# A change to a kernel

A Trainium2 kernel in raw Bass. Each change is traced through the code before it is run; then its result is given, and at the end why.

## The inputs

From the reference program:

~~~python
D_MODEL = 1024
BATCH = 1
SEQ = 512
DEPTH = 1
DEC_BATCH = 1
DEC_SEQ = 64
PAST_LEN = 512
CHUNK = 64
SB_HEAD_DIM = 64
SB_HEADS = D_MODEL // 128
SB_WIDTH = SB_HEADS * SB_HEAD_DIM
SB_QBLOCK = 128
LRU_WIDTH = D_MODEL // 2
LRU_BLOCKS = 8
LRU_BLOCK_DIM = LRU_WIDTH // LRU_BLOCKS
LRU_C = 8.0
CONV_W = 4
SSM_INNER = D_MODEL // 2
SSM_HEAD_DIM = 64
SSM_HEADS = SSM_INNER // SSM_HEAD_DIM
SSM_GROUPS = 2
SSM_HPG = SSM_HEADS // SSM_GROUPS
SSM_STATE = 128
SSM_CONV_DIM = SSM_INNER + 2 * SSM_GROUPS * SSM_STATE
MIX_WIDTH = SB_WIDTH + LRU_WIDTH + SSM_INNER
N_BRANCH = 3
IN_SPLITS = (SB_WIDTH, 2 * SB_WIDTH, 3 * SB_WIDTH,
             3 * SB_WIDTH + LRU_WIDTH, 3 * SB_WIDTH + 2 * LRU_WIDTH,
             3 * SB_WIDTH + 2 * LRU_WIDTH + SSM_INNER,
             3 * SB_WIDTH + 2 * LRU_WIDTH + SSM_INNER + SSM_CONV_DIM)
IN_PROJ_WIDTH = IN_SPLITS[-1] + SSM_HEADS
N_EXPERT_GROUPS = 4
EXPERTS_PER_GROUP = 8
N_EXPERTS = N_EXPERT_GROUPS * EXPERTS_PER_GROUP
~~~

The reference program's inputs, by name, type and shape:

~~~text
x_prompt: float32 [1, 512, 1024]
x_sample: float32 [1, 64, 1024]
cache_sb_k: float32 [1, 1, 512, 8, 64]
cache_sb_v: float32 [1, 1, 512, 8, 64]
state_lru_conv: float32 [1, 1, 3, 512]
state_lru_h: float32 [1, 1, 512]
state_ssm_conv: float32 [1, 1, 3, 1024]
state_ssm_h: float32 [1, 1, 8, 64, 128]
g_mix: float32 [1, 1024]
w_in: float32 [1, 1024, 4104]
w_gate: float32 [1, 1024, 3072]
b_gate: float32 [1, 3072]
w_branch_out: float32 [1, 1536, 1024]
w_out: float32 [1, 1024, 1024]
lru_conv_w: float32 [1, 4, 512]
lru_conv_b: float32 [1, 512]
lru_w_a: float32 [1, 8, 64, 64]
lru_b_a: float32 [1, 512]
lru_w_x: float32 [1, 8, 64, 64]
lru_b_x: float32 [1, 512]
lru_lambda: float32 [1, 512]
ssm_conv_w: float32 [1, 4, 1024]
ssm_conv_b: float32 [1, 1024]
ssm_dt_bias: float32 [1, 8]
ssm_a_log: float32 [1, 8]
ssm_d: float32 [1, 8]
ssm_norm_g: float32 [1, 512]
g_ffn: float32 [1, 1024]
w_router_group: float32 [1, 1024, 4]
b_router_group: float32 [1, 4]
w_router_expert: float32 [1, 1024, 32]
b_router_expert: float32 [1, 32]
w_expert_gate: float32 [1, 32, 1024, 512]
w_expert_up: float32 [1, 32, 1024, 512]
w_expert_down: float32 [1, 32, 512, 1024]
g_final: float32 [1024]
~~~

## The kernel

This version passes the check below. Parts that the changes do not touch are left out, as marked.

~~~python
from contextlib import ExitStack
import concourse.bass as bass
from concourse import mybir
F32 = mybir.dt.float32
F32R = mybir.dt.float32r
I32 = mybir.dt.int32
U32 = mybir.dt.uint32
ALU = mybir.AluOpType
ACT = mybir.ActivationFunctionType
AXX = mybir.AxisListType.X
P = 128
D = 1024
SEQ = 512
DEC = 64
PAST = 512
T = SEQ + DEC
HALF = T // 2
KD = D // P
TT = [(t * P, P) for t in range(SEQ // P)] + [(SEQ, DEC)]
NT = len(TT)
# ... lines 21 to 23 left out
KB = SEQ // P
W = 512
# ... lines 26 to 33 left out
SAMP = SEQ + GAP
# ... lines 35 to 40 left out
NG = 4
EPG = 8
NE = NG * EPG
DE = D // 2
BLK = 64
NA = T * 2
OVB = NA // (BLK + 1) + 1
OVB += OVB % 2
EPAIRS = NE // 2
OPAIRS = OVB // 2
NPC = EPAIRS + OPAIRS
# ... lines 52 to 64 left out
ROUND = 12582912.0
# ... lines 66 to 79 left out
NSLOT = 4
ITEMS = [("v", c, t, 0, 0) for ts in ((0, 1), (2,), (3,), (4,)) for c in range(2) for t in ts]
# ... lines 82 to 101 left out
OUT0 = len(ITEMS)
for _t in range(NT):
    ITEMS += [("o", _t, q, UIX[("out", 256 * q)], 0) for q in range(4)]
DVE_KINDS = ("k", "b", "o")
# ... lines 106 to 116 left out
SLOT, BEFORE, ARRIVAL = {0: 0, 1: FIRST_SLOT, 2: FIRST_SLOT + 1}, {0: None, 1: None, 2: None}, {0: 1, 1: 1, 2: 1}
# ... lines 118 to 125 left out
        _s = min((0, 2), key=lambda s: max(_free[s], _free[s + 1]))
    elif _u in (26, 28, OUTU + 1, OUTU + 3):
        _s = SLOT[_u - 1] + 1
    else:
        _s = min(range(NSLOT), key=lambda s: _free[s])
# ... lines 131 to 145 left out
    _e = 1 if _it[0] in DVE_KINDS else 0
# ... lines 147 to 154 left out
def job(item, *what):
    JOBS.setdefault(item, []).append((what[0], what[1:]))
for _u in SPLITS:
    job(SPLIT_AT[_u], "split", _u)
for _t in range(2, NT):
# ... lines 160 to 169 left out
for _s in range(MIX1 - MIX0):
# ... lines 171 to 190 left out
for _t in range(NT):
# ... lines 192 to 197 left out
    _s = MIX1 + SSD0 + 8 * _c
# ... lines 199 to 203 left out
for _i, _s in enumerate((26, 28)):
    job(MIX1 + _s, "mix_split", 1, _i)
for _t, _s in enumerate((34, 40, 48, 56, 63)):
    job(MIX1 + _s, "mix_split", 2, _t)
for _c in range(KD):
    for _h in range(2):
        job(min(IDX[("b", _c, _h, 2)] + 2, OUT0), "merged_split", _c, _h)
# ... lines 211 to 223 stand in the diff
    del JOBS[_i]
def trunk_and_experts(nc, a, o):
    ctx = ExitStack()
    with ctx:
# ... lines 228 to 236 left out
        def take(n):
            cut[0] += n
            assert cut[0] <= ARENA, cut[0]
            return cut[0] - n
        def at(off, *dims):
            n = 1
            for d in dims:
                n *= d
            v = arena[:, off:off + n]
            if len(dims) == 2:
                v = v.rearrange("p (a b) -> p a b", a=dims[0])
            if len(dims) == 3:
                v = v.rearrange("p (a b c) -> p a b c", a=dims[0], b=dims[1])
            return v
        def region(name, off, n, dt=F32R):
            return nc.alloc_sbuf_tensor_at(name, [P, n], dt, offset=arena_at + 4 * off)[:, :]
        ident, u_incl, u_strict, neg_l, neg_ones, ones, att_mask, ssd_mask = (
            at(take(P), P) for _ in range(8))
        cpar = at(take(NPAR), NPAR)
        cst = at(take(NST), NST)
        rowc = at(take(60), 60)
# ... lines 258 to 264 left out
        merged_off = take(KD * T)
# ... lines 266 to 280 left out
        early = region("early", early_off, NSLOT * 2048, F32)
# ... lines 282 to 315 left out
        first = region("first", cut[0], 2 * 2048, F32)
# ... lines 317 to 364 left out
        wexp_off = front
# ... lines 366 to 368 left out
        u2_off = take(2 * D)
        u2 = [at(u2_off + D * i, D) for i in range(2)]
# ... lines 371 to 377 stand in the diff
        iota_pf = at(u2T_off + D + OVB * NE + P, P)
        g_ffn_off = take(D)
        g_ffn = at(g_ffn_off, D)
        lg = at(take(NT * 36), NT, 36)
        v_top = [at(take(NT), NT) for _ in range(2)]
        masked_off = take(2 * NT * NE)
        e_masked = at(masked_off, NT, NE)
        e_cand = at(masked_off + NT * NE, NT, NE)
        picked = at(masked_off, 2, NT, NE)
        hot_off = take(2 * NT * NE)
        e_hot = [at(hot_off + NT * NE * s, NT, NE) for s in range(2)]
        both_hot = at(hot_off, 2, NT, NE)
# ... lines 390 to 400 stand in the diff
        tok_no = at(take(NT * P), NT * P).bitcast(I32)
        cut[0] = merged_off
# ... lines 403 to 410 left out
        y_high = region("y_high", y_off, D)
        y_rest = region("y_rest", g_ffn_off, D)
# ... lines 413 to 420 stand in the diff
            for d in dims:
                n *= d
            cs[0] += n
            assert cs[0] <= small + SMALL
            return at(cs[0] - n, *dims)
# ... lines 426 to 439 left out
        ss2 = tiny(8)
        rs2 = tiny(8)
# ... lines 442 to 448 stand in the diff
        iota_f = tiny(NE)
        tok_id = tiny(NT).bitcast(I32)
        iota_i = tiny(NE).bitcast(I32)
        tok_f = tiny(NT)
        tab = tiny(NPC).bitcast(I32)
        slot_tok = tiny(NPC)
        slot_weight = tiny(NPC)
        weight_now = tiny(1)
        idx_now = tiny(1).bitcast(I32)
        over_total = tiny(1).bitcast(I32)
        over_expert = tiny(OVB).bitcast(I32)
# ... lines 460 to 462 left out
        zb = ps("zb", [P, 2, 512])
        zz = [za, zb]
        oa = ps("oa", [P, 512])
        ms = ps("ms", [P, 512])
# ... lines 467 to 469 left out
        names = """
            route_ps route_in routed mix_high mix_rest vp_in consts gmix_in ut_u ut_h high_r rest_r wdt_r
            gb_zero par_in bc_in kp_in par_up ssq_r var_r std_r xn_r pe_par xt_ps ut_r pj_full pj_act pj_dve
            kp_ps kp_r ko_ps ko_r dt_ps dt_raw dt_r z_r nab_r ln_e l_r sp_r zw_r s_sum w_r_ o_r o_out
            masked conv_c silu_t silu_r turn_ps turn_r lruw_in lruw_z lru_ps lru_tr lru_ac lru_gt lru_m2
            lru_mu lru_h ob_r hs_ps hs_r td_r dec_ps acs_r d_r ea_r em_r e_r m_r xdt_r xdd_r tz_r mix_ps
            hcd_r h_r y0_r y1_r y2_r yg_r ssy_r vy_r sy_r yn_r yt_ps oc_r so_ps so_r so_out v_out tl_out
            tl_ps tl_r gm_r gains_in u2_r u2t_ps u2t_r lg_ps lg_r ids_r fexp_in fexp_r idx_r idx_seen xg_in
            xt2_ps xt2_a xt2_d wu_in wd_in gate_done up_done gate_th gate_mul hid_r hidt_ps hidt_r down_a
            down_b yh_r yl_r hot_r sc_ps sc_r over_ps over_r fin_r fin_out dve_c pool_c sp_dve sp_act lru_pool side_dma""".split()
        S = {n: sem(n) for n in names}
        x_in = [sem(f"x_in{t}") for t in range(NT)]
        wg_in = [sem(f"wg_in{s}") for s in range(2)]
        ko_out = [sem(f"ko_out{s}") for s in range(2)]
        u2_out = [sem(f"u2_out{s}") for s in range(2)]
# ... lines 485 to 510 left out
        def _(sp):
# ... lines 512 to 553 left out
            def load(kind, i, first, second, turn=0):
# ... lines 555 to 558 left out
                if i is not None:
                    sp.wait_ge(S[used], i - before + 1)
                k = (DE if kind == "down" else D) // P
                for j, w in enumerate((first, second)):
                    half = dst[:, k * j:k * (j + 1), :].rearrange("p k f -> p (k f)").unsqueeze(1)
                    sp.dma_start(half, expert_w(name, w)).then_inc(arrived, 16)
            def expert_w(name, e):
                return a[name][0].rearrange("e (p k) f -> p e (k f)", p=P)[:, bass.ds(e, 1), :]
            sp.wait_ge(S["gm_r"], 4 * KD)
            sp.wait_ge(S["so_out"], 32)
# ... lines 569 to 576 stand in the diff
            load("gate", None, 1, 1 + EPAIRS, 1)
            with sp.Fori(0, EPAIRS // 2 - 1) as ii:
                for turn in range(2):
# ... lines 580 to 582 left out
                    load("down", i + 1, i + 1, i + 1 + EPAIRS)
# ... lines 584 to 590 stand in the diff
                    more.enter_context(sp.If(total > j))
# ... lines 592 to 596 left out
            for t, (o0, n) in enumerate(TT):
                sp.wait_ge(S["fin_r"], t + 1)
                dst = o["y_p"][0, o0:o0 + n, :] if t < NT - 1 else o["y_s"][0]
                sp.dma_start(dst, h[0:n, t, :]).then_inc(S["fin_out"], 16)
            sp.wait_ge(S["fin_out"], 16 * NT)
# ... lines 602 to 607 left out
        def _(pe):
# ... lines 609 to 889 left out
            def ffn_turn(t):
                o0, n = TT[t]
                z = zz[t % 2]
                pe.wait_ge(S["u2_r"], t + 1)
                if t >= 2:
                    pe.wait_ge(S["u2t_r"], t - 1)
                for k in range(KD):
# ... lines 897 to 902 stand in the diff
                pe.wait_ge(S["u2t_r"], t + 1)
                for k in range(KD):
                    m = pe.matmul(ms[0:n, t * 36:(t + 1) * 36], u2T[t % 2][:, k, 0:n], w_r[:, k, :],
                                  start=k == 0, stop=k == KD - 1)
                m.then_inc(S["lg_ps"], 1)
# ... lines 908 to 925 left out
            def scatter_over(j):
                for k in range(2 * NT):
# ... lines 928 to 932 left out
                    if k < 2:
                        pe.wait_ge(S["sc_r"], 2 * NT * (EPAIRS - 1))
# ... lines 935 to 941 left out
            def expert_pair(i, turn, before=True, over=None, first=False):
                mix = before and over is None
                pe.wait_ge(S["xg_in"], (i + 1) * 16)
# ... lines 945 to 951 stand in the diff
                                     xg.rearrange("s (p k) -> s k p", k=KD)[:, k, :], ident)
# ... lines 953 to 980 left out
                for q, done in enumerate(("down_a", "down_b")):
                    if before:
                        pe.wait_ge(S["yl_r"], 2 * i + q - 1)
                    for k in range(DE // P):
                        for j in range(2):
                            m = pe.matmul(zb[j * BLK:(j + 1) * BLK, q, :], hidT[:, k, j * BLK:(j + 1) * BLK],
# ... lines 987 to 1012 stand in the diff
            for n in range(NITEM + 1):
                for name, args in JOBS.get(n, []):
                    if name in steps:
# ... lines 1016 to 1033 stand in the diff
        @block.scalar
        def _(act):
            act.dma_start(st_a[0:KD, :], a["g_mix"][0].rearrange("(r p) -> r p", p=P)).then_inc(S["gmix_in"], 16)
            def x_norm(t):
# ... lines 1038 to 1267 left out
            def ffn_turn(t):
                o0, n = TT[t]
                act.wait_ge(S["u2_r"], t + 1)
                act.dma_start(u2d[o0:o0 + n, :], u2[t % 2][0:n, :]).then_inc(u2_out[t % 2], 16)
                act.wait_ge(S["u2t_ps"], t + 1)
                if t >= 2:
                    act.wait_ge(S["lg_ps"], t - 1)
                act.activation(u2T[t % 2][:, :, 0:n], zz[t % 2][:, :, :].rearrange("p a (b l) -> p (a b) l", l=P)
                               [:, :, 0:n], ACT.Copy).then_inc(S["u2t_r"], 1)
            def routing():
                act.wait_ge(S["fexp_in"], 1)
                act.activation(for_exp, for_exp, ACT.Exp).then_inc(S["fexp_r"], 1)
# ... lines 1280 to 1335 left out
            expert_pair(0, (0, 0), before=False)
            expert_pair(1, (1, 0))
# ... lines 1338 to 1344 stand in the diff
                    more.enter_context(act.If(total > j))
# ... lines 1346 to 1352 left out
        def bc(v, *shape):
            return v.to_broadcast(list(shape))
        @block.vector
        def _(dve):
            links = [0]
            def link(ins):
                links[0] += 1
                ins.then_inc(S["dve_c"], 1)
                dve.wait_ge(S["dve_c"], links[0])
# ... lines 1362 to 1625 left out
            def ssd_turn(c):
# ... lines 1627 to 1629 left out
                dve.tensor_tensor(out_mix[2][:, :, o0:o0 + n], oa[:, :].rearrange("p (j l) -> p j l", j=WT)[:, :, 0:n],
                                  bc(cpar[:, g:g + 4].unsqueeze(2), P, WT, n), ALU.mult).then_inc(S["oc_r"], 1)
            def ffn_norm(t):
# ... lines 1633 to 1638 left out
                if t == 0:
# ... lines 1640 to 1652 stand in the diff
                return bc(v.unsqueeze(1), P, k, v.shape[-1])
            def one_hot(ts, dst, values, top, cand, key, keys):
                nt, k = ts.stop - ts.start, values.shape[-1]
                dst, values, cand = (v[:, ts] for v in (dst, values, cand))
                top, key = top[:, ts], key[:, ts]
                def wide(v):
                    return bc(v.unsqueeze(2), P, nt, k)
                link(dve.tensor_reduce(top, values, AXX, ALU.max))
                link(dve.tensor_tensor(cand, values, wide(top), ALU.is_equal))
# ... lines 1662 to 1781 stand in the diff
                    n = TT[t][1]
# ... lines 1783 to 1787 left out
            def add_over(j):
                for k in range(2 * NT):
# ... lines 1790 to 1792 left out
                    if j == 0:
                        dve.wait_ge(S["sc_r"], 2 * NT * (EPAIRS - 2) + k + 1)
# ... lines 1795 to 1797 left out
            def expert_pair(i, turn, before=True, over=None, first=False):
                mix = before and over is None
                behind = not first
# ... lines 1801 to 1806 stand in the diff
                dve.scalar_tensor_tensor(out=gate_t, in0=gate_t, scalar=1.0, in1=za[:, 0, :],
# ... lines 1808 to 1837 left out
            def final_norm(t):
# ... lines 1839 to 1841 left out
                dve.wait_ge(S["gains_in"], 32)
                link(dve.reciprocal(rs3[0:n, t:t + 1], rs3[0:n, t:t + 1]))
# ... lines 1844 to 1852 stand in the diff
            x_turn(1)
# ... lines 1854 to 1858 left out
            for n in range(NITEM + 1):
                for name, args in JOBS.get(n, []):
                    if name in steps:
# ... lines 1862 to 1878 stand in the diff
            for t in range(NT):
# ... lines 1880 to 1885 left out
        def _(pool):
# ... lines 1887 to 2041 left out
                    pool.tensor_tensor(v, v, gtmp[k % 2], ALU.add).then_inc(S["gm_r"], 1)
            def ffn_norm(t):
                n = TT[t][1]
                if t == 0:
                    pool.wait_ge(S["gm_r"], 4 * KD)
                    pool.wait_ge(S["so_out"], 32)
                    pool.dma_start(g_ffn, a["g_ffn"][0:1, :].partition_broadcast(P)).then_inc(S["gains_in"], 16)
            steps = {f.__name__: f for f in (att_after, lru, ssd_decay, ssd_exp, ssd_mix, ffn_norm)}
            for n in range(NITEM + 1):
                if n == MIX1:
                    lru_weights()
                for name, args in JOBS.get(n, []):
                    if name in steps:
# ... lines 2055 to 2065 stand in the diff
            def expert_pair(i, turn, before=True):
# ... lines 2067 to 2087 stand in the diff
        ("lru_conv_p", (1, 1, GAP, W)), ("lru_h_p", (1, 1, W)), ("ssm_conv_p", (1, 1, GAP, XBC)),
        ("ssm_h_p", (1, 1, HEADS, HD, STATE)),
# ... lines 2090 to 2106 left out
~~~

## The check

Each version is built for the chip and then run in the instruction-level simulator with its race detector on. The run must end, and the outputs must be finite and agree with the reference within bounds. A version can fail by a data race, a semaphore race, a deadlock, NaN or inf, wrong values, a read of memory that it has not written, or a refusal by the build. The simulator fills memory that was never written with NaN and refuses most reads of bytes that still belong to an earlier tile.

## Change 1, to the kernel above

~~~diff
--- before.py
+++ after.py
@@ -211,13 +211,29 @@
 job(MIX1 + SSD0 + 4, "tails_turn", 0)
 job(MIX1 + SSD0 + 8 * 3 + 7, "state_out", 0)
 job(MIX1 + SSD0 + 8 * 4 + 7, "state_out", 1)
-for _t in range(NT):
-    job(OUT0 + 4 * (_t + 1), "ffn_norm", _t)
-    job(OUT0 + 4 * (_t + 1) + 2, "ffn_turn", _t)
-NEARLY = 3
+for _t in range(NT - 1):
+    _s = OUT0 + 4 * (_t + 1)
+    job(_s, "ffn_norm", _t)
+    job(_s + 2, "ffn_turn", _t)
+    _l = 3 if _t < NT - 2 else 2
+    job(_s + _l, "logits", _t)
+    if _t < NT - 2:
+        job(_s + 4, "pick_group", _t)
+        job(_s + 5, "pick_first", _t)
+        job(_s + 6, "pick_second", _t)
+        job(_s + 7, "ranks", _t)
+        job(_s + 7, "place_tile", _t)
+    else:
+        job(_s + 2, "pick_group", _t)
+        job(_s + 3, "pick_first", _t)
+_e = OUT0 + 4 * NT
+for _w in (("pick_second", NT - 2), ("ranks", NT - 2), ("ffn_norm", NT - 1), ("place_tile", NT - 2), ("hots", 0, NT - 1),
+           ("ffn_turn", NT - 1), ("logits", NT - 1), ("table", 0, NT - 1), ("pick_group", NT - 1),
+           ("pick_first", NT - 1), ("pick_second", NT - 1), ("ranks", NT - 1), ("place_tile", NT - 1),
+           ("hots", NT - 1, NT), ("table", NT - 1, NT), ("slots", 0), ("weights", 0)):
+    job(_e, *_w)
 NBANK = 4
 NMIX = 2 + NT
-job(OUT0 + 4 * NEARLY + 5, "early", 0)
 NITEM = len(ITEMS)
 for _i, _j in [(k, v) for k, v in JOBS.items() if k > NITEM]:
     JOBS.setdefault(NITEM, []).extend(_j)
@@ -371,7 +387,8 @@
         u2T_off = take(2 * D)
         u2T = [at(u2T_off + D * i, KD, P) for i in range(2)]
         place_hot = at(merged_off + D, 2 * NT, P)
-        col_hot = at(merged_off + D + 2 * NT * P, 2 * NT, NPC)
+        col_hot = at(merged_off + D + 2 * NT * P, 2 * NT, EPAIRS)
+        col_weight = at(merged_off + D + 2 * NT * (P + EPAIRS), 2 * NT, EPAIRS)
         g_fin = at(u2T_off, D)
         over_cmp = at(u2T_off + D, OVB, NE)
         iota_p = at(u2T_off + D + OVB * NE, P).bitcast(I32)
@@ -390,11 +407,13 @@
         hot_sum = at(take(NT * NE), NT, NE)
         g_cand = at(take(NT * NG), NT, NG)
         g_hot = at(take(NT * NG), NT, NG)
-        g_max, g_key, e_key, p_sel = (at(take(NT), NT) for _ in range(4))
+        g_max, g_key, p_sel = (at(take(NT), NT) for _ in range(3))
+        e_key = at(take(2 * NT), NT, 2)
         for_exp = at(take(NT * NG + NT), NT * NG + NT)
         tile_base = at(take((NT + 1) * NE), NT + 1, NE)
         n_over, over_incl, over_start = (at(take(NE), NE) for _ in range(3))
-        rank, first, expert, blk_no, place, col, side, is_over, div = (at(take(2 * NT), 2, NT) for _ in range(9))
+        rank, first, twice, place, col, side, is_over, div = (at(take(2 * NT), NT, 2) for _ in range(8))
+        even = at(take(EPAIRS), EPAIRS)
         eid = at(take(OVB), OVB)
         take(-cut[0] % 8)
         slot_hot = region("slot_hot", take(NT * P), NT * P)
@@ -413,8 +432,9 @@
         over_high = region("over_high", u2_off, D)
         over_rest = region("over_rest", u2_off + D, D)
         over_hot = region("over_hot", u2T_off + D, NT * P)
+        over_place = at(wexp_off + 16384, 2 * NT, P)
+        over_col, over_weight = (at(wexp_off + 16384 + 2 * NT * (P + OPAIRS * i), 2 * NT, OPAIRS) for i in range(2))
         square = [at(wexp_off + 16384 + 512 * i, 512) for i in range(2 * NT)]
-        col_weight = at(merged_off + D + 2 * NT * P + 2 * NT * NPC, 2 * NT, NPC)
         cs = [small]
         def tiny(*dims):
             n = 1
@@ -442,7 +462,7 @@
         w_r = tiny(KD, 36)
         w_dt_hr = region("w_dt_high_r", small, KD * 8).rearrange("p (k n) -> p k n", k=KD)
         w_dt_rr = region("w_dt_rest_r", w_dt_off, KD * 8).rearrange("p (k n) -> p k n", k=KD)
-        w_sel = tiny(2, NT)
+        w_sel = tiny(NT, 2)
         ss3 = tiny(2, NT)
         rs3 = tiny(8)
         rev = tiny(NE)
@@ -569,8 +589,6 @@
             sp.wait_ge(S["tl_out"], 16 * 6)
             load("gate", None, 0, EPAIRS)
             sp.wait_ge(S["pj_full"], NITEM)
-            for s in range(2):
-                sp.wait_ge(u2_out[s], 16 * ((NT + 1 - s) // 2))
             load("up", None, 0, EPAIRS)
             load("down", None, 0, EPAIRS)
             sp.wait_ge(S["xg_in"], 16)
@@ -584,7 +602,7 @@
             last = EPAIRS - 1
             load("up", last, last, last + EPAIRS)
             load("down", last, last, last + EPAIRS)
-            sp.wait_ge(S["routed"], 2)
+            sp.wait_ge(S["routed"], 3)
             total = sp.value_load(over_total[0:1, 0:1], min_val=0, max_val=OVB)
             with ExitStack() as more:
                 for j in range(OPAIRS):
@@ -897,6 +915,8 @@
                     m = pe.transpose(z[:, k // 4, (k % 4) * P:(k % 4) * P + n], u2[t % 2][0:n, k * P:(k + 1) * P],
                                      ident[0:n, 0:n])
                 m.then_inc(S["u2t_ps"], 1)
+            def logits(t):
+                o0, n = TT[t]
                 if t == 0:
                     pe.wait_ge(S["side_dma"], 32)
                     pe.wait_ge(S["so_r"], 2)
@@ -945,7 +965,7 @@
                 if before:
                     pe.wait_ge(S["hidt_r"], i)
                 else:
-                    pe.wait_ge(S["routed"], 3)
+                    pe.wait_ge(S["routed"], 2)
                 for k in range(KD):
                     z = oa if k < KD // 2 else ms
                     m = pe.transpose(z[:, (k % 4) * P:(k % 4 + 1) * P],
@@ -987,26 +1007,37 @@
                                           w_d[:, j * (DE // P) + k, q * 512:(q + 1) * 512],
                                           start=k == 0, stop=k == DE // P - 1)
                     m.then_inc(S[done], 1)
-            def ranks():
-                pe.wait_ge(S["route_in"], 1)
-                pe.matmul(ms[:, 0:NT * NE], u_strict, hot_sum, start=True, stop=False)
-                pe.matmul(ms[:, 0:NT * NE], ones, tile_base[:, 0:NT, :], start=False, stop=True)
-                pe.matmul(ms[:, NT * NE:(NT + 1) * NE], ones, tile_base[:, NT, :], start=True, stop=True
-                          ).then_inc(S["route_ps"], 1)
-            def table():
-                pe.wait_ge(S["route_in"], 2)
+            def ranks(t):
+                pe.wait_ge(S["route_in"], t + 1 if t < NT - 1 else NT + 1)
+                cols = slice(t * NE, (t + 1) * NE)
+                pe.matmul(oa[:, cols], u_strict, hot_sum[:, t, :], start=True, stop=False)
+                m = pe.matmul(oa[:, cols], ones, tile_base[:, t, :], start=False, stop=True)
+                if t == NT - 1:
+                    m = pe.matmul(oa[:, NT * NE:(NT + 1) * NE], ones, tile_base[:, NT, :], start=True, stop=True)
+                m.then_inc(S["route_ps"], 1)
+            def table(lo, hi):
+                pe.wait_ge(S["route_in"], NT if hi < NT else NT + 2)
+                for c in range(2 * lo, 2 * hi):
+                    m = pe.matmul(zb[:, 0, 0:EPAIRS], place_hot[:, c, :], col_hot[:, c, :], start=c == 0,
+                                  stop=c == 2 * NT - 1)
+                if hi == NT:
+                    m.then_inc(S["route_ps"], 1)
+            def weights(_):
+                pe.wait_ge(S["route_in"], NT + 3)
                 for c in range(2 * NT):
-                    m = pe.matmul(ms[:, 0:NPC], place_hot[:, c, :], col_hot[:, c, :], start=c == 0,
+                    m = pe.matmul(zb[:, 1, 0:EPAIRS], place_hot[:, c, :], col_weight[:, c, :], start=c == 0,
                                   stop=c == 2 * NT - 1)
                 m.then_inc(S["route_ps"], 1)
-                pe.wait_ge(S["route_in"], 3)
-                for c in range(2 * NT):
-                    m = pe.matmul(ms[:, P:P + NPC], place_hot[:, c, :], col_weight[:, c, :], start=c == 0,
-                                  stop=c == 2 * NT - 1)
+            def over_tables():
+                pe.wait_ge(S["route_in"], NT + 4)
+                for q, cols in enumerate((over_col, over_weight)):
+                    for c in range(2 * NT):
+                        m = pe.matmul(zb[:, q, 0:OPAIRS], over_place[:, c, :], cols[:, c, :], start=c == 0,
+                                      stop=c == 2 * NT - 1)
                 m.then_inc(S["route_ps"], 1)
             steps = {f.__name__: f for f in (past_keys, keys_out, dt_turn, att_scores, att_after, att_values,
                                              state_in, ssm_turn, lru, ssd_decay, ssd_mix, ssd_turn, tails_turn,
-                                             state_out, ffn_turn, params, x_turn)}
+                                             state_out, ffn_turn, logits, ranks, table, weights, params, x_turn)}
             x_turn(0)
             gain_turn()
             x_turn(1)
@@ -1016,18 +1047,18 @@
                         steps[name](*args)
                 if n < NITEM:
                     item(n)
-            ranks()
-            table()
             expert_pair(0, (0, 0), before=False)
             expert_pair(1, (1, 0), first=True)
             with pe.Fori(1, EPAIRS // 2) as ii:
                 expert_pair(2 * ii, (0, ii))
                 expert_pair(2 * ii + 1, (1, ii))
-            pe.wait_ge(S["routed"], 2)
+            pe.wait_ge(S["routed"], 3)
             total = pe.value_load(over_total[0:1, 0:1], min_val=0, max_val=OVB)
             with ExitStack() as more:
                 for j in range(OPAIRS):
                     more.enter_context(pe.If(total > j))
+                    if j == 0:
+                        over_tables()
                     expert_pair(EPAIRS + j, ((EPAIRS + j) % 2, (EPAIRS + j) // 2), over=j)
                     scatter_over(j)
             scatter(EPAIRS - 1, range(2 * NT))
@@ -1338,7 +1369,7 @@
             with act.Fori(1, EPAIRS // 2) as ii:
                 expert_pair(2 * ii, (0, ii))
                 expert_pair(2 * ii + 1, (1, ii))
-            act.wait_ge(S["routed"], 2)
+            act.wait_ge(S["routed"], 3)
             total = act.value_load(over_total[0:1, 0:1], min_val=0, max_val=OVB)
             with ExitStack() as more:
                 for j in range(OPAIRS):
@@ -1640,13 +1671,6 @@
                     dve.wait_ge(S["gains_in"], 16)
                 dve.scalar_tensor_tensor(out=u2[t % 2][0:n, :], in0=h[0:n, t, :], scalar=rs2[0:n, t:t + 1],
                                          in1=g_ffn[0:n, :], op0=ALU.mult, op1=ALU.mult).then_inc(S["u2_r"], 1)
-            def ffn_turn(t):
-                n = TT[t][1]
-                if t == 0:
-                    link(dve.memset(lg, 0.0))
-                dve.wait_ge(S["lg_ps"], t + 1)
-                dve.tensor_tensor(lg[0:n, t, :], ms[0:n, t * 36:(t + 1) * 36], rowc[0:n, 24:60], ALU.add
-                                  ).then_inc(S["lg_r"], 1)
             def per(v, k):
                 return bc(v.unsqueeze(2), P, NT, k)
             def across(v, k=NT):
@@ -1662,120 +1686,143 @@
                 link(dve.tensor_tensor(cand, cand, across(keys, nt), ALU.mult))
                 link(dve.tensor_reduce(key, cand, AXX, ALU.max))
                 link(dve.tensor_tensor(dst, across(keys, nt), wide(key), ALU.is_equal))
-            def choose(ts):
-                g_lg, e_lg = lg[:, :, 0:NG], lg[:, :, NG:NG + NE]
-                dve.wait_ge(S["lg_r"], ts.stop)
-                if ts.start == 0:
+            def pick_group(t):
+                n = TT[t][1]
+                ts = slice(t, t + 1)
+                if t == 0:
                     dve.wait_ge(S["ids_r"], 1)
                     dve.tensor_copy(iota_f, iota_i)
                     dve.tensor_scalar(tok_f, tok_id, 1.0, None, ALU.add)
-                    link(dve.tensor_scalar(rev, iota_i, -1.0, float(NE), ALU.mult, ALU.add))
+                    dve.tensor_scalar(even, iota_i[:, 0:EPAIRS], 2.0, None, ALU.mult)
+                    dve.memset(tile_base[:, 0, :], 0.0)
+                    dve.tensor_scalar(rev, iota_i, -1.0, float(NE), ALU.mult, ALU.add)
+                    link(dve.memset(lg, 0.0))
                     link(dve.memset(tok_f[DEC:P, NT - 1:NT], 0.0))
-                one_hot(ts, g_hot, g_lg, g_max, g_cand, g_key, rev[:, 0:NG])
+                dve.wait_ge(S["lg_ps"], t + 1)
+                dve.tensor_tensor(lg[0:n, t, :], ms[0:n, t * 36:(t + 1) * 36], rowc[0:n, 24:60], ALU.add
+                                  ).then_inc(S["lg_r"], 1)
+                dve.wait_ge(S["lg_r"], t + 1)
+                one_hot(ts, g_hot, lg[:, :, 0:NG], g_max, g_cand, g_key, rev[:, 0:NG])
                 link(dve.tensor_scalar(g_cand[:, ts], g_hot[:, ts], BIG, -BIG, ALU.mult, ALU.add))
-                for t in range(ts.start, ts.stop):
-                    m = dve.tensor_tensor(e_masked[:, t, :].rearrange("p (g e) -> p g e", g=NG),
-                                          e_lg[:, t, :].rearrange("p (g e) -> p g e", g=NG),
-                                          bc(g_cand[:, t, :].unsqueeze(2), P, NG, EPG), ALU.add)
-                link(m)
-                one_hot(ts, e_hot[0], e_masked, v_top[0], e_cand, e_key, rev)
+                link(dve.tensor_tensor(e_masked[:, t, :].rearrange("p (g e) -> p g e", g=NG),
+                                       lg[:, t, NG:NG + NE].rearrange("p (g e) -> p g e", g=NG),
+                                       bc(g_cand[:, t, :].unsqueeze(2), P, NG, EPG), ALU.add))
+            def pick_first(t):
+                ts = slice(t, t + 1)
+                one_hot(ts, e_hot[0], e_masked, v_top[0], e_cand, e_key[:, :, 0], rev)
                 link(dve.scalar_tensor_tensor(out=e_masked[:, ts], in0=e_hot[0][:, ts], scalar=-BIG,
                                               in1=e_masked[:, ts], op0=ALU.mult, op1=ALU.add))
-                one_hot(ts, e_hot[1], e_masked, v_top[1], e_cand, e_key, rev)
-                if ts.stop == NT:
+            def pick_second(t):
+                ts = slice(t, t + 1)
+                one_hot(ts, e_hot[1], e_masked, v_top[1], e_cand, e_key[:, :, 1], rev)
+                if t == NT - 1:
                     for s in range(2):
-                        m = dve.memset(e_hot[s][DEC:P, NT - 1, :], 0.0)
+                        m = dve.memset(e_hot[s][DEC:P, t, :], 0.0)
                     link(m)
-                else:
-                    link(dve.memset(tile_base[:, 0, :], 0.0))
-                link(dve.tensor_tensor(hot_sum[:, ts], e_hot[0][:, ts], e_hot[1][:, ts], ALU.add))
-                for t in range(ts.start, ts.stop):
-                    m = dve.tensor_tensor(tile_base[:, t + 1, :], tile_base[:, t, :], hot_sum[:, t, :], ALU.add)
-                    if t < NT - 1:
-                        link(m)
-                if ts.stop == NT:
-                    m.then_inc(S["route_in"], 1)
-            def early(_):
-                choose(slice(0, NEARLY))
+                link(dve.tensor_tensor(hot_sum[:, t, :], e_hot[0][:, t, :], e_hot[1][:, t, :], ALU.add))
+                dve.tensor_tensor(tile_base[:, t + 1, :], tile_base[:, t, :], hot_sum[:, t, :], ALU.add
+                                  ).then_inc(S["route_in"], 1)
+                link(dve.tensor_scalar(twice[:, t, :], e_key[:, t, :], -2.0, 2.0 * NE, ALU.mult, ALU.add))
+                link(dve.tensor_scalar(side[:, t, :], twice[:, t, :], 2.0 * EPAIRS, None, ALU.is_ge))
+                link(dve.scalar_tensor_tensor(out=col[:, t, :], in0=side[:, t, :], scalar=-2.0 * EPAIRS,
+                                              in1=twice[:, t, :], op0=ALU.mult, op1=ALU.add))
+            def place_tile(t):
+                dve.wait_ge(S["route_ps"], t + 1)
+                link(dve.tensor_tensor(picked[:, :, t, :], both_hot[:, :, t, :],
+                                       bc(oa[:, t * NE:(t + 1) * NE].unsqueeze(1), P, 2, NE), ALU.mult))
+                link(dve.tensor_reduce(rank[:, t, :], picked[:, :, t, :], AXX, ALU.add))
+                dve.scalar_tensor_tensor(out=place[:, t, :], in0=side[:, t, :], scalar=float(BLK), in1=rank[:, t, :],
+                                         op0=ALU.mult, op1=ALU.add)
+                link(dve.scalar_tensor_tensor(out=col[:, t, :], in0=rank[:, t, :], scalar=float(BLK),
+                                              in1=col[:, t, :], op0=ALU.is_ge, op1=ALU.add))
+            def flat(v):
+                return v.rearrange("p t s -> p (t s)")
+            def hots(lo, hi):
+                cs, k = slice(2 * lo, 2 * hi), 2 * (hi - lo)
+                if lo == 0:
+                    dve.wait_ge(S["ids_r"], 2)
+                    dve.wait_ge(S["pj_full"], NITEM)
+                    link(dve.tensor_copy(iota_pf, iota_p))
+                dve.tensor_tensor(place_hot[:, cs], bc(iota_pf.unsqueeze(1), P, k, P),
+                                  bc(flat(place)[:, cs].unsqueeze(2), P, k, P), ALU.is_equal)
+                link(dve.tensor_tensor(col_hot[:, cs], bc(even.unsqueeze(1), P, k, EPAIRS),
+                                       bc(flat(col)[:, cs].unsqueeze(2), P, k, EPAIRS), ALU.is_equal))
+                c4 = col_hot.rearrange("p (t s) c -> p t (s c)", s=2)[:, lo:hi]
+                dve.tensor_tensor(c4, c4, bc(tok_f[:, lo:hi].unsqueeze(2), P, hi - lo, 2 * EPAIRS), ALU.mult
+                                  ).then_inc(S["route_in"], 1)
+            def slots(_):
+                dve.tensor_tensor(for_exp[:, 0:NT * NG].rearrange("p (t g) -> p t g", t=NT), lg[:, :, 0:NG],
+                                  per(g_max, NG), ALU.subtract)
+                dve.tensor_tensor(for_exp[:, NT * NG:], v_top[1], v_top[0], ALU.subtract).then_inc(S["fexp_in"], 1)
+                dve.wait_ge(S["route_ps"], NT + 1)
+                dve.tensor_scalar(tab[:, 0:EPAIRS], zb[:, 0, 0:EPAIRS], -1.0, 0.0, ALU.add, ALU.max
+                                  ).then_inc(S["routed"], 1)
+                dve.tensor_copy(slot_tok[:, 0:EPAIRS], zb[:, 0, 0:EPAIRS])
+                dve.tensor_scalar(n_over, oa[:, NT * NE:(NT + 1) * NE], -1.0, None, ALU.add)
+            def weights(_):
+                dve.wait_ge(S["fexp_r"], 1)
+                link(dve.tensor_reduce(p_sel, for_exp[:, 0:NT * NG].rearrange("p (t g) -> p t g", t=NT), AXX,
+                                       ALU.add))
+                link(dve.tensor_scalar(w_sel[:, :, 0], for_exp[:, NT * NG:], 1.0, None, ALU.add))
+                link(dve.tensor_tensor(w_sel[:, :, 0], w_sel[:, :, 0], p_sel, ALU.mult))
+                link(dve.reciprocal(w_sel[:, :, 0], w_sel[:, :, 0]))
+                link(dve.tensor_tensor(w_sel[:, :, 1], w_sel[:, :, 0], for_exp[:, NT * NG:], ALU.mult))
+                link(dve.tensor_tensor(col_weight, bc(even.unsqueeze(1), P, 2 * NT, EPAIRS),
+                                       bc(flat(col).unsqueeze(2), P, 2 * NT, EPAIRS), ALU.is_equal))
+                dve.memset(w_sel[DEC:P, NT - 1, :], 0.0)
+                link(dve.memset(slot_weight, 0.0))
+                dve.tensor_tensor(col_weight, col_weight, bc(flat(w_sel).unsqueeze(2), P, 2 * NT, EPAIRS), ALU.mult
+                                  ).then_inc(S["route_in"], 1)
+                dve.wait_ge(S["route_ps"], NT + 2)
+                dve.tensor_copy(slot_weight[:, 0:EPAIRS], zb[:, 1, 0:EPAIRS]).then_inc(S["routed"], 1)
+                dve.wait_ge(S["routed"], 2)
             def floor_div(dst, src, d):
                 link(dve.tensor_scalar(dst, src, 1.0 / d, 0.5 / d - 0.5, ALU.mult, ALU.add))
                 link(dve.tensor_scalar(dst, dst, ROUND, None, ALU.add))
                 link(dve.tensor_scalar(dst, dst, ROUND, None, ALU.subtract))
-            def routing():
-                g_lg = lg[:, :, 0:NG]
-                choose(slice(NEARLY, NT))
-                dve.wait_ge(S["ids_r"], 2)
-                dve.tensor_copy(iota_pf, iota_p)
-                dve.tensor_tensor(for_exp[:, 0:NT * NG].rearrange("p (t g) -> p t g", t=NT), g_lg, per(g_max, NG),
-                                  ALU.subtract)
-                dve.tensor_tensor(for_exp[:, NT * NG:], v_top[1], v_top[0], ALU.subtract).then_inc(S["fexp_in"], 1)
-                def pick(dst, v):
-                    link(dve.tensor_tensor(picked, both_hot, bc(v, P, 2, NT, NE), ALU.mult))
-                    link(dve.tensor_reduce(dst, picked, AXX, ALU.add))
-                def each(v):
-                    return v.unsqueeze(1).unsqueeze(1)
-                pick(expert, each(iota_f))
-                link(dve.tensor_scalar(side, expert, float(EPAIRS), None, ALU.is_ge))
-                link(dve.scalar_tensor_tensor(out=col, in0=side, scalar=-float(EPAIRS), in1=expert,
-                                              op0=ALU.mult, op1=ALU.add))
-                dve.wait_ge(S["route_ps"], 1)
-                pick(rank, ms[:, 0:NT * NE].rearrange("p (t e) -> p t e", t=NT).unsqueeze(1))
-                link(dve.tensor_scalar(n_over, ms[:, NT * NE:(NT + 1) * NE], -1.0, None, ALU.add))
+            def over_counts():
                 floor_div(n_over, n_over, BLK)
                 link(dve.tensor_scalar(n_over, n_over, 0.0, None, ALU.max))
                 link(dve.tensor_tensor_scan(over_incl, ones[:, 0:NE], n_over, 0.0, ALU.mult, ALU.add))
-                link(dve.tensor_tensor(over_start, over_incl, n_over, ALU.subtract))
-                pick(first, each(over_start))
+                dve.tensor_tensor(over_start, over_incl, n_over, ALU.subtract)
+                link(dve.tensor_tensor(over_cmp, bc(over_incl.unsqueeze(1), P, OVB, NE),
+                                       bc(iota_f[:, 0:OVB].unsqueeze(2), P, OVB, NE), ALU.is_le))
+                link(dve.tensor_reduce(eid, over_cmp, AXX, ALU.add))
+                dve.tensor_scalar(over_expert, eid, float(NE - 1), None, ALU.min)
+                dve.tensor_copy(over_total, over_incl[:, NE - 1:NE]).then_inc(S["routed"], 1)
+            def over_tables():
+                link(dve.tensor_tensor(picked, both_hot, bc(over_start.unsqueeze(1).unsqueeze(1), P, 2, NT, NE),
+                                       ALU.mult))
+                link(dve.tensor_reduce(first.rearrange("p t s -> p s t"), picked, AXX, ALU.add))
                 floor_div(div, rank, BLK)
                 link(dve.scalar_tensor_tensor(out=place, in0=div, scalar=-float(BLK), in1=rank,
                                               op0=ALU.mult, op1=ALU.add))
                 link(dve.tensor_scalar(is_over, div, 0.0, None, ALU.is_gt))
                 link(dve.scalar_tensor_tensor(out=first, in0=first, scalar=-1.0, in1=div, op0=ALU.add, op1=ALU.add))
-                link(dve.tensor_scalar(div, first, float(OPAIRS), None, ALU.is_ge))
-                link(dve.scalar_tensor_tensor(out=first, in0=div, scalar=-float(OPAIRS), in1=first,
+                link(dve.tensor_scalar(side, first, float(OPAIRS), None, ALU.is_ge))
+                link(dve.scalar_tensor_tensor(out=first, in0=side, scalar=-float(OPAIRS), in1=first,
                                               op0=ALU.mult, op1=ALU.add))
-                link(dve.tensor_scalar(first, first, float(EPAIRS), None, ALU.add))
-                for own, over in ((side, div), (col, first)):
-                    link(dve.tensor_tensor(over, over, own, ALU.subtract))
-                    link(dve.tensor_tensor(over, over, is_over, ALU.mult))
-                    link(dve.tensor_tensor(own, own, over, ALU.add))
+                link(dve.scalar_tensor_tensor(out=col, in0=first, scalar=1.0, in1=is_over, op0=ALU.add, op1=ALU.mult))
+                link(dve.tensor_scalar(col, col, -1.0, None, ALU.add))
                 link(dve.scalar_tensor_tensor(out=place, in0=side, scalar=float(BLK), in1=place,
                                               op0=ALU.mult, op1=ALU.add))
-                flat = [v.rearrange("p s t -> p (s t)") for v in (place, col)]
                 k2 = 2 * NT
-                dve.tensor_tensor(place_hot, bc(iota_pf.unsqueeze(1), P, k2, P), bc(flat[0].unsqueeze(2), P, k2, P),
-                                  ALU.is_equal)
-                link(dve.tensor_tensor(col_hot, bc(iota_f[:, 0:NPC].unsqueeze(1), P, k2, NPC),
-                                       bc(flat[1].unsqueeze(2), P, k2, NPC), ALU.is_equal))
-                c4 = col_hot.rearrange("p (s t) c -> p s t c", s=2)
-                for s_ in range(2):
-                    m = dve.tensor_tensor(c4[:, s_], c4[:, s_], per(tok_f, NPC), ALU.mult)
-                m.then_inc(S["route_in"], 1)
-                dve.wait_ge(S["route_ps"], 2)
-                dve.tensor_scalar(tab, ms[:, 0:NPC], -1.0, 0.0, ALU.add, ALU.max).then_inc(S["routed"], 1)
-                dve.tensor_copy(slot_tok, ms[:, 0:NPC])
-                link(dve.tensor_tensor(over_cmp, bc(over_incl.unsqueeze(1), P, OVB, NE),
-                                       bc(iota_f[:, 0:OVB].unsqueeze(2), P, OVB, NE), ALU.is_le))
-                link(dve.tensor_reduce(eid, over_cmp, AXX, ALU.add))
-                dve.tensor_scalar(over_expert, eid, float(NE - 1), None, ALU.min)
-                dve.tensor_copy(over_total, over_incl[:, NE - 1:NE]).then_inc(S["routed"], 1)
-                dve.wait_ge(S["fexp_r"], 1)
-                link(dve.tensor_reduce(p_sel, for_exp[:, 0:NT * NG].rearrange("p (t g) -> p t g", t=NT), AXX,
-                                       ALU.add))
-                link(dve.tensor_scalar(w_sel[:, 0, :], for_exp[:, NT * NG:], 1.0, None, ALU.add))
-                link(dve.tensor_tensor(w_sel[:, 0, :], w_sel[:, 0, :], p_sel, ALU.mult))
-                link(dve.reciprocal(w_sel[:, 0, :], w_sel[:, 0, :]))
-                link(dve.tensor_tensor(w_sel[:, 1, :], w_sel[:, 0, :], for_exp[:, NT * NG:], ALU.mult))
-                dve.tensor_tensor(col_weight, bc(iota_f[:, 0:NPC].unsqueeze(1), P, k2, NPC),
-                                  bc(flat[1].unsqueeze(2), P, k2, NPC), ALU.is_equal)
-                w4 = col_weight.rearrange("p (s t) c -> p s t c", s=2)
-                link(dve.memset(w_sel[DEC:P, :, NT - 1], 0.0))
-                for s_ in range(2):
-                    m = dve.tensor_tensor(w4[:, s_], w4[:, s_], per(w_sel[:, s_, :], NPC), ALU.mult)
-                m.then_inc(S["route_in"], 1)
-                dve.wait_ge(S["route_ps"], 3)
-                dve.tensor_copy(slot_weight, ms[:, P:P + NPC]).then_inc(S["routed"], 1)
-                dve.wait_ge(S["routed"], 3)
+                dve.tensor_tensor(over_place, bc(iota_pf.unsqueeze(1), P, k2, P),
+                                  bc(flat(place).unsqueeze(2), P, k2, P), ALU.is_equal)
+                for dst in (over_col, over_weight):
+                    m = dve.tensor_tensor(dst, bc(iota_f[:, 0:OPAIRS].unsqueeze(1), P, k2, OPAIRS),
+                                          bc(flat(col).unsqueeze(2), P, k2, OPAIRS), ALU.is_equal)
+                link(m)
+                c4 = over_col.rearrange("p (t s) c -> p t (s c)", s=2)
+                dve.tensor_tensor(c4, c4, bc(tok_f.unsqueeze(2), P, NT, 2 * OPAIRS), ALU.mult)
+                dve.tensor_tensor(over_weight, over_weight, bc(flat(w_sel).unsqueeze(2), P, k2, OPAIRS), ALU.mult
+                                  ).then_inc(S["route_in"], 1)
+                dve.wait_ge(S["route_ps"], NT + 3)
+                cols = slice(EPAIRS, NPC)
+                dve.tensor_scalar(tab[:, cols], zb[:, 0, 0:OPAIRS], -1.0, 0.0, ALU.add, ALU.max)
+                dve.tensor_copy(slot_tok[:, cols], zb[:, 0, 0:OPAIRS])
+                dve.tensor_copy(slot_weight[:, cols], zb[:, 1, 0:OPAIRS]).then_inc(S["routed"], 1)
+                dve.wait_ge(S["routed"], 4)
             def add(i, parts, behind=True):
                 for k in parts:
                     q, t = divmod(k, NT)
@@ -1801,6 +1848,8 @@
                 dve.wait_ge(S["xt2_ps"], i + 1)
                 dve.tensor_copy(xT[:, KD // 2:KD, :], ms[:, :].rearrange("p (k l) -> p k l", k=4)
                                 ).then_inc(S["xt2_d"], 1)
+                if not before:
+                    over_counts()
                 if mix:
                     add(i - 1, range(6), behind)
                 dve.wait_ge(S["gate_th"], i + 1)
@@ -1844,9 +1893,9 @@
                 dve.scalar_tensor_tensor(out=hv, in0=hv, scalar=rs3[0:n, t:t + 1], in1=g_fin[0:n, :],
                                          op0=ALU.mult, op1=ALU.mult).then_inc(S["fin_r"], 1)
             steps = {f.__name__: f for f in (past_keys, dt_turn, att_scores, att_soft, conv, silu, ssm_turn, lru,
-                                             lru_scan, ssd_decay, ssd_exp, ssd_mix, ssd_norm, ssd_turn, ffn_norm, ffn_turn,
-                                             split, mix_split, merged_split, params, early, x_turn, u_split,
-                                             x_norm)}
+                                             lru_scan, ssd_decay, ssd_exp, ssd_mix, ssd_norm, ssd_turn, ffn_norm,
+                                             split, mix_split, merged_split, params, x_turn, u_split, x_norm,
+                                             pick_group, pick_first, pick_second, place_tile, hots, slots, weights)}
             x_norm(0)
             x_norm(1)
             x_turn(0)
@@ -1862,17 +1911,18 @@
                         steps[name](*args)
                 if n < NITEM:
                     item(n)
-            routing()
             expert_pair(0, (0, 0), before=False)
             expert_pair(1, (1, 0), first=True)
             with dve.Fori(1, EPAIRS // 2) as ii:
                 expert_pair(2 * ii, (0, ii))
                 expert_pair(2 * ii + 1, (1, ii))
-            dve.wait_ge(S["routed"], 2)
+            dve.wait_ge(S["routed"], 3)
             total = dve.value_load(over_total[0:1, 0:1], min_val=0, max_val=OVB)
             with ExitStack() as more:
                 for j in range(OPAIRS):
                     more.enter_context(dve.If(total > j))
+                    if j == 0:
+                        over_tables()
                     expert_pair(EPAIRS + j, ((EPAIRS + j) % 2, (EPAIRS + j) // 2), over=j)
                     add_over(j)
             add(EPAIRS - 1, range(NT))
@@ -2055,11 +2105,12 @@
                         steps[name](*args)
                 if n < NITEM:
                     item(n)
+            pool.wait_ge(S["lg_ps"], NT - 1)
+            pool.iota(tok_no, [[1, NT * P]], base=1, channel_multiplier=0)
+            pool.iota(iota_p, [[1, P]], base=0, channel_multiplier=0).then_inc(S["ids_r"], 1)
             pool.wait_ge(S["lg_ps"], NT)
             pool.dma_start(g_fin, a["g_final"].rearrange("(o d) -> o d", o=1).partition_broadcast(P)
                            ).then_inc(S["gains_in"], 16)
-            pool.iota(tok_no, [[1, NT * P]], base=1, channel_multiplier=0)
-            pool.iota(iota_p, [[1, P]], base=0, channel_multiplier=0).then_inc(S["ids_r"], 1)
             pool.wait_ge(S["routed"], 1)
             for s in range(2):
                 pool.wait_ge(u2_out[s], 16 * ((NT + 1 - s) // 2))
@@ -2067,21 +2118,26 @@
                 if before:
                     pool.wait_ge(S["xg_in"], i * 16)
                     pool.wait_ge(S["xt2_ps"], i)
-                pool.tensor_copy(idx_now, tab[:, bass.ds(i, 1)]).then_inc(S["idx_r"], 1)
+                if before:
+                    pool.tensor_copy(idx_now, tab[:, bass.ds(i, 1)]).then_inc(S["idx_r"], 1)
+                else:
+                    pool.sem_inc(S["idx_r"], 1)
                 pool.wait_ge(S["idx_r"], i + 1)
                 pool.sem_inc(S["idx_seen"], 1)
                 pool.indirect_dma_start(out=xg, out_offset=None, in_=u2d, in_offset=bass.IndirectOffsetOnAxis(
-                    ap=idx_now, axis=0)).then_inc(S["xg_in"], 16)
+                    ap=idx_now if before else tab[:, 0:1], axis=0)).then_inc(S["xg_in"], 16)
             expert_pair(0, (0, 0), before=False)
             expert_pair(1, (1, 0))
             with pool.Fori(1, EPAIRS // 2) as ii:
                 expert_pair(2 * ii, (0, ii))
                 expert_pair(2 * ii + 1, (1, ii))
-            pool.wait_ge(S["routed"], 2)
+            pool.wait_ge(S["routed"], 3)
             total = pool.value_load(over_total[0:1, 0:1], min_val=0, max_val=OVB)
             with ExitStack() as more:
                 for j in range(OPAIRS):
                     more.enter_context(pool.If(total > j))
+                    if j == 0:
+                        pool.wait_ge(S["routed"], 4)
                     expert_pair(EPAIRS + j, ((EPAIRS + j) % 2, (EPAIRS + j) // 2))
 OUTS = [("y_p", (1, SEQ, D)), ("y_s", (1, DEC, D)),
         ("k_p", (1, 1, SEQ, HEADS, HD)), ("v_p", (1, 1, SEQ, HEADS, HD)),
~~~

### Trace

1. Inventory, in diff order.
- JOBS: `ffn_norm`, `ffn_turn`, `logits`, `pick_*`, `ranks`, `place_tile` per tile, then an ordered list at `_e`; `early` and `NEARLY` go.
- Layout: `col_hot`/`col_weight` become `2*NT x EPAIRS`; `even`, `twice` are new; arrays become `(NT, 2)`; `over_place`, `over_col`, `over_weight` sit at `wexp_off + 16384`.
- SP: the `u2_out` wait before up/down loads goes; `routed` 2 becomes 3.
- PE: logits split out; `ranks` in `oa`; `table`, `weights`, `over_tables` in `zb`.
- ACT: `routed` 3.
- DVE: routing cut into steps; `over_counts` in pair 0; `over_tables` in the first If.
- Pool: iotas at `lg_ps` NT-1; pair 0 gathers through `tab[:, 0:1]`; `routed` 3 and 4.

2. Job order. NT = 5, `_e` = OUT0+20 = NITEM. Tile 0: norm +4, turn +6, logits +7, group +8, first +9, second +10, ranks and place +11. Tile 2: norm +12, turn +14, logits +15, group +16, first +17, second +18, ranks and place +19. Tile 3: norm +16, turn, logits and group +18, first +19. At +18 `pick_second(2)` was inserted before `pick_group(3)`. At +19 `ranks(2)`/`place_tile(2)` precede `pick_first(3)`. All sequences are in tile order.

3. `route_in`. DVE increments: `pick_second(0..3)` give 1..4, `hots(0,4)` 5, `pick_second(4)` 6, `hots(4,5)` 7, `weights` 8, `over_tables` 9. PE waits: `ranks(t)` t+1, `table(0,4)` NT=5, `ranks(4)` NT+1=6, `table(4,5)` 7, `weights` 8, `over_tables` 9. They match.

4. `route_ps`. PE gives `ranks` 1..5, the finished table 6, weights 7, overflow 8. DVE waits t+1, NT+1=6, NT+2=7, NT+3=8. `table(0,4)` correctly gives none, since only `hi == NT` increments.

5. Can the queues lock? At +11 PE needs DVE's +10 increment, and DVE then needs PE's +11 result. At +18 PE `ffn_turn(3)` needs `u2_r` 4 from DVE's +16; ACT copies; PE `logits(3)` gives `lg_ps` 4; DVE `pick_group(3)` takes it. At `_e`: DVE second 3, PE ranks 3, DVE norm 4, place 3, hots (needs `ids_r` 2 from Pool, which needs only `lg_ps` 4), PE turn 4, logits 4, table. DVE `pick_group(4)` needs `lg_ps` 5, and PE reaches it after `u2_r` 5. No cycle.

6. Bank `ms`: may `logits(t+1)` write while DVE reads `ms` for tile t? PE has no `lg_r` wait. The chain is `u2_r` t+2 from DVE `ffn_norm(t+1)`. At +8 `pick_group(0)` was inserted before `ffn_norm(1)`; the same holds at +12 and +16; group 3 at +18 precedes norm 4 at +20. `dve.wait_ge(S["lg_r"], t + 1)` also completes the read first. No collision.

7. Bank `oa`: `ranks(t)` against DVE's read for t-1. `place_tile(0)` at +11 is linked before `pick_second(1)` at +14; 1 at +15 before +18; 2 at +19 before +20; place 3 precedes second 4 in the list. The other `oa` read, `n_over`, precedes `routed` 2, for which PE pair 0 waits. Each `start=True` meets only closed groups. 192 columns fit one bank.

8. Bank `zb`: `ffn_turn(3)` used it, and ACT's read ended by `u2t_r` 4, for which `logits(3)` waited. `ffn_turn(4)` uses `za`. The table group stays open from c=7 to c=8, and only `oa` matmuls come between, so nothing clears its bits. `weights` uses the other bank.

9. Values. `rev` = 32-id, so `twice` = -2·key+64 = 2·id. `side` = 2·id >= 32; `col` = 2·id-32·side, plus 1 when rank >= 64. `even` = 2c, so overflow rows never match a main column. `place` = 64·side+rank. Dead rows of tile 4 have `tok_f` 0 and `w_sel` 0. `picked[:, :, t]` overwrites `e_masked` and `e_cand` of tile t only after `pick_second(t)`. Flattened (t s) order agrees among `place`, `col`, `tok_f` and `w_sel`.

10. Same-engine reads. The Trainium skill's Vector engine page says a same-engine read after write needs a semaphore. `rank`, `side`, `col` and `twice` are linked; `place` is followed by a linked instruction; `even` and `tok_f` precede two links; `n_over` is followed by the many links of `weights`. `over_start` precedes links too. This closes.

11. Memory. `iota_p` is in `u2T[1]` at D+576, `iota_pf` ends at D+832; `u2T[1]` is last read by `logits(3)`, hence `lg_ps` 4. Tile 4 uses `u2T[0]`, and `g_fin` waits for `lg_ps` 5. `place_hot` over `merged` waits for `pj_full` NITEM. The offsets end at D+1600, below 4608. What lay under `tok_no` and the `rank` arrays earlier is in omitted lines; neighbouring routing arrays were already written during the output items.

12. SP now loads up/down at `pj_full` NITEM, before the `u2` copies end. `u2_off` is taken after the weights, so `u2` itself is outside. Whether a scratch of `ffn_norm(4)` lies in those buffers is in omitted lines. Pool keeps both `u2_out` waits before its gather of `u2d`.

13. Pool pair 0: `sem_inc(S["idx_r"], 1)` then a wait for 1, one source. `tab[:, 0:1]` is written before `routed` 1, which Pool waits for. Pair 1 copies after `xg_in` 16 and brings `idx_r` to 2. `tab` and `slot_tok` columns 16..24 remain unwritten until `over_tables`; only overflow pairs index them by the printed lines, and Pool waits for `routed` 4.

14. `routed`: tab 1, slot weights 2, `over_total` 3, overflow tables 4. PE pair 0 waits 2, all value loads wait 3. `over_expert` is written just before increment 3 on the same FIFO engine.

15. Overflow branch: `over_place`, `over_col` and `over_weight` take 1460 words at `wexp_off + 16384`. A pair's matrix is 8192 words, with gate (two turns), up and down, so this appears to be a weight buffer. SP's first overflow load has no printed wait for `routed` 4, so a DMA could overlap DVE's table. This needs `total > 0`. 1152 picks over 32 experts average 36 against a block of 64; an expert needs at least 65. With moderately balanced routing the branch is skipped.

16. Weighing. The main path closes in counts, banks, order and values. The riskiest new access is `ranks(t)` into `oa` against DVE's read, closed by `pe.wait_ge(S["route_in"], t + 1 ...)`. Remaining risks are the overflow scratch in the weight buffer, if the data overflows, and the removed `u2_out` wait. The forecast is a pass, with a data race as the likeliest alternative.

Verdict before the run: it passes the check (chance of passing: 69 in 100).

### Result

The version deadlocked.

~~~text
DeadlockException: Deadlock detected!
simulate(): machine quiescent with 8 timeline(s) still parked — deadlock:
  Core 0: DVE waits for an instruction of its own.
  The program has branches, so an instruction said to be still to come may never run.
  Core 0: DVE is stuck at I-10553 (TensorScalarPtr, kernel.py:1893): dve_c (Sem230) is 257 and must be >= 271. DVE I-10561 (Reciprocal, kernel.py:1892) would add 1, but comes 5 instructions after this wait, on the same engine; 3 more instructions would add to it.
  Core 0: PL is stuck at I-11113 (EventSemaphore, just after kernel.py:2127): barrier_Pool_Activation_PE_DVE_SP_gather (Sem96) is 1 and must be >= 4. SP I-11110 (Drain) would add 1, but comes 10 instructions after I-691, where SP is stuck; 2 more instructions would add to it.
  Core 0: SP is stuck at I-691 (DMACopy, kernel.py:618): fin_r (Sem228) is 0 and must be >= 1. DVE I-10553 (TensorScalarPtr, kernel.py:1893) would add 1, but DVE is stuck at it; 4 more instructions would add to it.
  Core 0: PE is stuck at I-11107 (EventSemaphore, just after kernel.py:944): barrier_Pool_Activation_PE_DVE_SP_release (Sem97) is 0 and must be >= 1. PL I-11114 (EventSemaphore) would add 4, but comes 1 instruction after I-11113, where PL is stuck.
  Core 0: ACT is stuck at I-8371 (Activation, kernel.py:1340): sc_r (Sem225) is 157 and must be >= 158. DVE I-10556 (TensorTensor, kernel.py:1834) would add 1, but comes 2 instructions after I-10553, 
~~~

## Trying a fix

DVE stands at kernel.py:1893 in `final_norm`, with `dve_c` at 257 against a wait for 271. `link` raises `links[0]` while the kernel is built, so links inside a branch are counted whether or not it runs. Change 1's call of `over_tables()` under `dve.If(total > j)` traces fourteen: three in `floor_div`, eleven written out. 257 + 14 = 271, so the branch was skipped; SP's `fin_r` and ACT's `sc_r` waits are held by DVE. The message is cut during ACT's line. The branch's links need a count that nothing behind it waits on. `fexp_in` serves without a new semaphore: it stands at 1, and DVE's wait for `fexp_r` in `weights` puts ACT's only printed wait on it earlier. Links in `over_counts` always run.

~~~diff
--- before.py
+++ after.py
@@ -1387,8 +1387,10 @@
         def _(dve):
             links = [0]
+            chain = ["dve_c", links]
             def link(ins):
-                links[0] += 1
-                ins.then_inc(S["dve_c"], 1)
-                dve.wait_ge(S["dve_c"], links[0])
+                name, count = chain
+                count[0] += 1
+                ins.then_inc(S[name], 1)
+                dve.wait_ge(S[name], count[0])
             def x_norm(t):
                 n = TT[t][1]
@@ -1792,4 +1794,5 @@
                 dve.tensor_copy(over_total, over_incl[:, NE - 1:NE]).then_inc(S["routed"], 1)
             def over_tables():
+                chain[:] = "fexp_in", [1]
                 link(dve.tensor_tensor(picked, both_hot, bc(over_start.unsqueeze(1).unsqueeze(1), P, 2, NT, NE),
                                        ALU.mult))
@@ -1814,4 +1817,5 @@
                                           bc(flat(col).unsqueeze(2), P, k2, OPAIRS), ALU.is_equal)
                 link(m)
+                chain[:] = "dve_c", links
                 c4 = over_col.rearrange("p (t s) c -> p t (s c)", s=2)
                 dve.tensor_tensor(c4, c4, bc(tok_f.unsqueeze(2), P, NT, 2 * OPAIRS), ALU.mult)
~~~

With the fourteen links on `fexp_in`, counted from 1 to 15, `links[0]` no longer depends on the branch, so the stuck wait asks for 257 and the final norms can release SP and ACT. No semaphore or space is added. A race that the deadlock hid, or wrong routed values, may still show at the end; the run had already passed the expert pairs, which makes a pass likely. The overflow branch itself stays untested by this data. Chance of passing: 85 in 100.

The patched version passed the check.

The run confirms that the final norms no longer wait for increments of a skipped branch; the patched version was not run on a chip. The patch cures the fault: the program's own counts change, no wait is dropped, and nothing of change 1 is given up. The arithmetic of the overflow branch and its links on `fexp_in` stay unproven. A semaphore of its own in `names` would serve as well, if one is still free; the left-out lines leave that open.

## Why change 1 failed

The deciding rule comes from the code: a build-time count must not include increments that a runtime branch may skip when a wait behind the branch uses that count, unless the path not taken makes them up. Before the change, `routing()` ran its links unconditionally, so every increment counted there also ran. The Trainium skill's page on debugging hangs names an unsatisfiable semaphore wait as a cause of kernel hangs, so a chip would hang too on such input (not run).

The trace in hindsight. Step 15 was right that the branch is likely skipped, which the run bears out. It then treated a skipped branch as harmless, and never asked what code after the branch expects. Step 10 took `link` as closing each hazard without asking what its body, `links[0] += 1`, counts. Steps 3, 4 and 14 balanced `route_in`, `route_ps` and `routed`, but no step balanced `dve_c`. Step 5's "No cycle" looked only at the job queues, and step 16's "closes in counts" was therefore false. Step 16 also weighed the overflow branch only for data that overflows, so its forecast of a pass, or else most likely a data race, missed the wait that fails when the data does not overflow.

The printed lines sufficed: the body of `link`, its uses in `over_tables`, the `dve.If`, and `link(dve.reciprocal(...))` in `final_norm`.

The risk that step 15 names, `over_place` at `wexp_off + 16384` in what appears to be a weight buffer, was not exercised because the branch was skipped. The patched version keeps that placement, so its pass does not settle that risk.

To carry over. When code that uses a build-time semaphore counter moves under a runtime `If`, trace the not-taken path and compare the waits on that counter after the branch with the increments that really ran.
